# A change to a kernel

A Trainium2 kernel in Tile. Each change is traced through the code before it is run; then its result is given, and at the end why.

## The inputs

From the reference program:

~~~python
D_MODEL = 1024
BATCH = 1
SEQ = 256
DEPTH = 2
CTX_LEN = 256
GRID_W = 64
HEAD_DIM = 64
N_HEADS = 8
N_KV_HEADS = 2
GQA = N_HEADS // N_KV_HEADS
ATTN_WIDTH = N_HEADS * HEAD_DIM
KV_WIDTH = N_KV_HEADS * HEAD_DIM
WINDOW = 128
ATTN_BLOCK = 128
ATTN_SCALE = HEAD_DIM ** -0.5
ROPE_BASE = 10000.0
CONV_WIDTH = D_MODEL // 4
GM_WIDTH = D_MODEL // 4
GM_GROUPS = 4
GM_HEAD = GM_WIDTH // GM_GROUPS
CHUNK = 128
MIX_WIDTH = ATTN_WIDTH + CONV_WIDTH + GM_WIDTH
IN_WIDTH = ATTN_WIDTH + 2 * KV_WIDTH + 3 * CONV_WIDTH + 2 * GM_WIDTH
SPLIT_POINTS = (ATTN_WIDTH,
                ATTN_WIDTH + KV_WIDTH,
                ATTN_WIDTH + 2 * KV_WIDTH,
                ATTN_WIDTH + 2 * KV_WIDTH + CONV_WIDTH,
                ATTN_WIDTH + 2 * KV_WIDTH + 2 * CONV_WIDTH,
                ATTN_WIDTH + 2 * KV_WIDTH + 3 * CONV_WIDTH,
                ATTN_WIDTH + 2 * KV_WIDTH + 3 * CONV_WIDTH + GM_WIDTH)
N_GROUPS = 4
EXP_PER_GROUP = 8
TOP_K = 2
MOE_BLOCK = 128
def setup_inputs(seed=0):
    out = dict(first_inputs(seed))
    for name, value in second_inputs(seed + 1).items():
        if name != "x":
            out[name + "_2"] = value
    return out
def setup_inputs(seed=0):
    import zlib
    import numpy as np
    out = dict(_drawn_inputs(seed))
    spreads = {}
    factors = {'attn_sink': 8.0,
     'gm_bs': 5.396,
     'b_rg': 6.98,
     'b_re': 3.906,
     'swa_sinks_2': 8.0,
     'ssm_norm_w_2': 3.565,
     'norm_xq_w_2': 8.0,
     'norm_mem_w_2': 8.0}
    for name, (base, spread) in spreads.items():
        noise = np.random.default_rng([zlib.crc32(name.encode()), seed]).standard_normal(out[name].shape)
        drawn = base * np.exp(spread * noise) if base else spread * noise
        out[name] = __import__('jax').numpy.asarray(drawn.astype(out[name].dtype))
    for name, factor in factors.items():
        out[name] = (out[name] * factor).astype(out[name].dtype)
    return out
~~~

## The kernel

This version passes the check below. Parts that the changes do not touch are left out, as marked.

~~~python
import math
from collections import deque
from contextlib import ExitStack
from functools import partial
import numpy as np
import concourse.bass as bass
import concourse.tile as tile
from concourse import mybir
from concourse.bass import ds
import concourse._compat as _compat
def _warn_once_fixed(msg, *args, **kwargs):
    pass
# ... lines 13 to 24 left out
D = 1024
# ... lines 26 to 37 left out
def make_plan(caps, order):
    lists = {"b": [], "m": [], "s": []}
    p = 0
    while p < len(caps):
# ... lines 42 to 45 left out
        else:
            n = P // c
            assert caps[p:p + n] == [c] * n
            lists["m" if c == 64 else "s"].append((c, list(range(p, p + n)), 0))
            p += n
    groups, blocks, stages = [], [], []
    for i, pat in enumerate(order):
        ids = list(range(len(groups), len(groups) + len(pat)))
        groups += [lists[ch].pop(0) for ch in pat]
        blocks.append(ids)
        seq = [(z, g) for z in "ABC" for g in ids]
        if i == 0:
            a, b = ids
            seq = [("A", a), ("B", a), ("A", b), ("C", a), ("B", b), ("C", b)]
        stages += [(i, z, g) for z, g in seq]
    assert not any(lists.values())
    return groups, blocks, stages
def constants():
    f = np.float32
    i = np.arange(P)
    out = {}
    ident = np.eye(P, dtype=f)
    tri = np.concatenate([(i[:, None] <= i[None, :]).astype(f), np.ones((P, 384), f)], 1)
    mA = np.where(i[None, :] > i[:, None], f(NEG), f(0))
    mB = np.where(i[None, :] < i[:, None], f(NEG), f(0))
    mC = np.where(i[None, :] <= i[:, None], f(NEG), f(0))
    sel2 = np.zeros((P, 2), f)
    for j in range(4):
        sel2[32 * j, 0] = 1
        sel2[32 * j + 1, 1] = 1
    iota = np.tile(np.arange(256, dtype=f), (P, 1))
    rcol = np.stack([i, i % 64, i % 32, i + 128], 1).astype(f)
    w4 = np.tile(np.array([4, 3, 2, 1], f), (P, 1))
    w8 = np.tile(np.arange(8, 0, -1).astype(f), (P, 1))
    col = np.stack([31 - i + np.where(i < NSTATIC, 1 << 20, 0), i], 1).astype(f)
    cap4 = np.tile(np.array(CAPS[4], f), (P, 1))
    cap2 = np.tile(np.array(CAPS[2], f), (P, 1))
    out["cst_a"] = np.concatenate([ident, sel2, iota, rcol, w4, w8, col, cap4, cap2], 1)
    out["cst_m"] = np.concatenate([mA, mB, mC, tri], 1)
    def rot(half):
        r = np.zeros((P, P), f)
        for k in range(P):
            if k % (2 * half) < half:
                r[k, k + half] = -1
            else:
                r[k, k - half] = 1
        return r.T.copy()
    dup = [np.zeros((P, P), f) for _ in range(2)]
    for q in range(2):
        for m in range(P):
            dup[q][64 * q + m % 64, m] = 1
    freqs = (np.float32(10000.0) ** (-np.arange(16, dtype=f) / f(16))).astype(f)
    t = np.arange(S)
    row, colp = (t // 64).astype(f), (t % 64).astype(f)
    ang = np.zeros((P, S), f)
    for d in range(P):
        pos = row if d % 64 < 32 else colp
        ang[d] = pos * freqs[d % 16]
    out["cst_1"] = np.concatenate([rot(16), dup[0], dup[1], np.cos(ang), np.sin(ang)], 1)
    inv = (f(1.0) / (f(10000.0) ** (np.arange(0, 64, 2, dtype=f) / f(64)))).astype(f)
    ang2 = np.zeros((P, S), f)
    for d in range(P):
        ang2[d] = t.astype(f) * inv[d % 32]
    out["cst_2"] = np.concatenate([rot(32), dup[0], dup[1], np.cos(ang2), np.sin(ang2)], 1)
    return {k: np.ascontiguousarray(v, dtype=f) for k, v in out.items()}
def row_b(ap, n):
    return bass.AP(tensor=ap.tensor, offset=ap.offset, ap=[[0, P], [1, n]])
class Stream:
    UNIT = 2048
    def __init__(self, nc):
        self.nc = nc
        self.free = {}
        self.q, self.ready, self.n = deque(), deque(), 0
# ... lines 119 to 124 stand in the diff
        self.q.append((fn, level))
        self.pump()
    def pump(self):
        while self.q:
            fn, level = self.q[0]
            lv = [i for i in range(level, -1, -1) if self.free.get(i)]
            if not lv:
                return
            self.q.popleft()
            slot = self.free[lv[0]].popleft()
            t = slot[0].tile([P, self.UNIT], F32, name=f"wu{self.n}", tag=slot[1], bufs=1)
            self.n += 1
            fn(t)
            self.ready.append((t, slot))
    def get(self):
        assert self.ready, "stream empty"
# ... lines 141 to 147 stand in the diff
        for k0 in range(0, ks, per):
            kk = min(per, ks - k0)
            def fn(t, k0=k0, kk=kk):
                with queue or ExitStack():
                    i = (self.nc.gpsimd if queue else self.nc.sync).dma_start(
                        t[:, :kk * n].rearrange("p (k f) -> p k f", k=kk),
                        src[k0 * P:(k0 + kk) * P].rearrange("(k p) f -> p k f", p=P)).ins
                if not queue:
                    self.last = i
            self.push(fn, level)
    def push_ex(self, src, reg, k0, per, n):
        def fn(t):
            r = reg()
            self.last = self.nc.sync.dma_start(
                t[:, :per * n].rearrange("p (k f) -> p k f", k=per),
                src[ds(r, 1), k0 * P:(k0 + per) * P, :].rearrange("o (k p) f -> p (o k) f", p=P)).ins
        self.push(fn, 2)
    def get_kn(self, ks, n):
        per = self.UNIT // n
        units, views = [], []
        for k0 in range(0, ks, per):
            u = self.get()
            units.append(u)
            for k in range(min(per, ks - k0)):
                views.append(u[0][:, k * n:(k + 1) * n])
        return views, units
class Pair:
    def __init__(self, hi, lo):
        self.hi, self.lo = hi, lo
    def __getitem__(self, ix):
# ... lines 178 to 183 stand in the diff
        self.uid = 0
        self.modT, self.bada, self.plans = {}, {}, {}
    def rpool(self, name):
        return self.tc.tile_pool(name=name, bufs=1, side="right")
    def nm(self, s):
        self.uid += 1
        return f"{s}_{self.uid}"
    def ev(self, out, in_, scale=None, bias=None, eng=None):
        nc = self.nc
        n = in_.free_size()
        if eng is None:
            eng = "act" if self.ld["act"] <= self.ld["dve"] else "dve"
        self.ld[eng] += n + 150
        if eng == "act":
            if scale is None and bias is None:
                nc.scalar.copy(out, in_)
            else:
                nc.scalar.activation(out, in_, AF.Identity, scale=1.0 if scale is None else scale,
                                     bias=0.0 if bias is None else bias)
        else:
            if scale is None and bias is None:
                nc.vector.tensor_copy(out, in_)
            elif bias is None:
                nc.vector.tensor_scalar(out, in_, scale, None, op0=OP.mult)
            else:
                nc.vector.tensor_scalar(out, in_, scale, bias, op0=OP.mult, op1=OP.add)
    def pt(self, tag="mm", shape=None, dt=F32):
        return self.ps.tile(shape or [P, 512], dt, name=self.nm("ps" + tag), tag=tag,
                            bufs={"mm": 4, "t": 2, "s": 2}[tag])
    def mm(self, out, lhsT, rhs, start, stop):
        return self.nc.tensor.matmul(out, lhsT, rhs, start=start, stop=stop).ins
    def mm3(self, out, lhsT, rhs, start, stop):
        self.mm(out, lhsT.hi, rhs.hi, start, False)
        self.mm(out, lhsT.hi, rhs.lo, False, False)
        return self.mm(out, lhsT.lo, rhs.hi, False, stop)
    def pair(self, pool, shape, name, bufs=1):
        return Pair(*(pool.tile(shape, F32R, name=self.nm(name + z), tag=name + z, bufs=bufs) for z in "hl"))
    def split(self, out, src, eng="dve", hi_eng="act"):
        if hi_eng == "act":
            self.nc.scalar.copy(out.hi, src)
        else:
            self.nc.vector.tensor_copy(out.hi, src)
        e = self.nc.vector if eng == "dve" else self.nc.gpsimd
        e.tensor_tensor(out.lo, src, out.hi.bitcast(F32), op=OP.subtract)
        self.ld["act" if hi_eng == "act" else "dve"] += src.free_size() + 150
        if eng == "dve":
            self.ld["dve"] += src.free_size() + 150
    def get_split(self, n=256):
        ws = self.ws
        u = ws.get()
        if self.wsp:
            p = self.pair(self.wsp, [P, ws.UNIT], "wsplit", bufs=2)
        else:
            p = Pair(*(self.wb.tile([P, ws.UNIT], F32R, name=self.nm("wsplit"), tag=f"ws1_{self.wbi + z}", bufs=1)
                       for z in range(2)))
            self.wbi = 2 - self.wbi
        self.split(p, u[0], eng="dve")
        ws.done([u])
        return [p[:, k * n:(k + 1) * n] for k in range(ws.UNIT // n)]
    def tr(self, out, in_):
        n = in_.shape[0]
        self.nc.tensor.transpose(out, in_, self.ident[0:n, 0:n])
    def setup(self, es):
        nc, tc = self.nc, self.tc
        a = self.a
        cp = es.enter_context(tc.tile_pool(name="const", bufs=1))
        self.cp = cp
        crow = cp.tile([16, P], F32, name="crow")
        nc.sync.dma_start(crow[0:8, :], a["c"].rearrange("o (k p) -> (o k) p", p=P))
        nc.sync.dma_start(crow[8:16, :], a["c_ctx"].rearrange("(k p) -> k p", p=P))
        ca = cp.tile([P, a["cst_a"].shape[1]], F32, name="cst_a_sb")
# ... lines 255 to 279 left out
        with self.rpool("cst_tmp") as tp:
# ... lines 281 to 301 left out
    def ln_norm(self, pool, mv):
# ... lines 303 to 307 left out
        nb = pool.tile([P, 1], F32, name=self.nm("nb"), tag="nb", bufs=4)
        nc.vector.tensor_scalar(nb, mv[:, 0:1], rs, -1.0, op0=OP.mult, op1=OP.mult)
        return rs, nb
# ... lines 311 to 319 left out
    def push_cols(self, w, c0, c1, level=0):
        for c in range(c0, c1, 256):
            self.ws.push_kn(w[:, c:c + 256], KD, 256, level)
    def push_ada(self, l, n0, n1, level=0):
        for n in range(n0, n1):
            self.ws.push_kn(self.a["w_ada"][l][:, n * 512:(n + 1) * 512], KD, 512, level)
# ... lines 326 to 332 left out
    def ada_chunk(self, l, n, pool):
        nc = self.nc
        ps = self.pt("mm")
        w, units = self.ws.get_kn(KD, 512)
# ... lines 337 to 339 left out
        self.ws.done(units)
# ... lines 341 to 404 left out
    def softmax_pair(self, pool, sps, nk, scale, sink, P_out):
# ... lines 406 to 412 left out
        if sink is not None:
# ... lines 414 to 416 left out
            es = sm("es")
            nc.vector.tensor_tensor(es, sink, m, op=OP.subtract)
            nc.scalar.activation(es, es, AF.Exp)
# ... lines 420 to 429 left out
        if sink is not None:
            nc.vector.tensor_tensor(den, den, es, op=OP.add)
# ... lines 432 to 434 left out
    def gqa_attention(self, pool, qT, kdup, v, q0, keys, masks, sinkB, scale, out, gate=None, more=None):
# ... lines 436 to 441 left out
        for kv in range(2):
            PT = pool.tile([P, nk, 2, 2, P], F32, name=self.nm("PT"), tag="PT", bufs=1)
            for cc in range(2):
                c = 2 * kv + cc
                sps = []
                for par in range(2):
# ... lines 448 to 451 left out
                    sps.append(ps)
# ... lines 453 to 459 left out
                self.softmax_pair(pool, sps, nk * P, scale, None if sinkB is None else sinkB[:, 2 * c:2 * c + 2],
# ... lines 461 to 475 left out
        if gate is None:
# ... lines 477 to 481 left out
    def block1_layer(self, l, acc, hT, fill, after):
        nc, tc, a = self.nc, self.tc, self.a
        last = l == 1
        NT = 2 if last else 4
        N = NT * P
        es = ExitStack()
        e2 = ExitStack()
        mp = e2.enter_context(tc.tile_pool(name=f"mix{l}", bufs=1))
        mixT = mp.tile([P, KD, N], F32, name=f"mixT{l}")
        pq = nc.scalar if last else nc.sync
        wr = mp.tile([P, KD, 36], F32, name=f"wr{l}")
        pq.dma_start(wr[:, :, 0:4], a["w_rg"][l].rearrange("(k p) f -> p k f", p=P))
        pq.dma_start(wr[:, :, 4:36], a["w_re"][l].rearrange("(k p) f -> p k f", p=P))
        br = mp.tile([P, 36], F32, name=f"br{l}")
        pq.dma_start(br[:, 0:4], row_b(a["b_rg"][l], 4))
        pq.dma_start(br[:, 4:36], row_b(a["b_re"][l], 32))
        lgc, lbc = (self.rows_to_cols(mp, a[n][l].rearrange("(k p) -> k p", p=P), KD, n, pq)
                    for n in ("ln1_g", "ln1_b"))
        self.dense_in(l, last, NT, hT, fill, mixT)
        if l == 0:
            self.wb, self.wbi = self.wb_es.enter_context(self.rpool("wb")), 0
            self.ws.add(1, self.wb, self.SLOTS[1])
        else:
            self.hT1_es.close()
        mid = None
        if last:
            self.km = self.s2_es.enter_context(self.rpool("km"))
# ... lines 509 to 515 left out
        lp = es.enter_context(self.rpool(f"lp{l}"))
        logits = lp.tile([P, NT, 36], F32, name=f"logits{l}")
        tok = self.pair(es.enter_context(self.rpool(f"tokp{l}")), [P, NT, D], f"tok{l}")
        G2 = lp.tile([P, 1 if last else 2, D], F32, name=f"G2_{l}")
        def slots2():
            self.ws.add(2, es.enter_context(self.rpool(f"wc{l}")), self.SLOTS[2][l])
# ... lines 522 to 524 left out
        self.dense_out(l, last, NT, acc, mixT, wr, br, lgc, lbc, logits, tok, G2, mid)
        e2.close()
        if last:
            self.sp2 = self.s2_es.enter_context(tc.tile_pool(name="b2s", bufs=1))
        else:
            slots2()
        self.moe(l, NT, lp, tok, logits, acc, G2)
        self.ws.drop(2)
        es.close()
        after()
    def dense_in(self, l, last, NT, hT, fill, mixT):
# ... lines 536 to 538 left out
        with ExitStack() as es:
            dp = es.enter_context(self.rpool(f"din{l}"))
# ... lines 541 to 545 left out
            if hT is None:
                pre = []
                self.wsp = es.enter_context(tc.tile_pool(name=f"wsp{l}", bufs=1))
# ... lines 549 to 553 left out
            with self.rpool(f"att{l}") as ap_:
# ... lines 555 to 611 left out
                for c in range(2):
                    cc = dp.tile([P, N], F32, name=self.nm("cc"), tag="cc" if c else "cc0", bufs=1)
                    self.ev(cc, self.fm(w, c, hT, 0, N))
                    ccs.append(cc)
# ... lines 616 to 665 left out
    def push_dense(self, l, level):
# ... lines 667 to 675 left out
        self.ws.push_kn(self.a["w_out"][l][:, 0:512], KD, 512, level)
    def dense_out(self, l, last, NT, acc, mixT, wr, br, lgc, lbc, logits, tok, G2, mid):
# ... lines 678 to 681 left out
        with tc.tile_pool(name=f"dout{l}", bufs=1) as dp:
# ... lines 683 to 721 left out
            def g2():
# ... lines 723 to 725 left out
                self.bcast(dp, [G2[:, w_, :] for w_ in range(nw)], cols2.rearrange("p w k -> p (w k)"))
            for h in range(2):
                wo, units = self.ws.get_kn(KD, 512)
                c = slice(h * 512, (h + 1) * 512)
                for t in range(NT):
# ... lines 731 to 733 left out
                    r = acc[t][:, c]
# ... lines 735 to 743 left out
                    pl = self.pt("s")
                    for k in range(4):
                        last_mm = self.mm(pl[:, :36], zT[:, k, :], wrA[:, who[t], 4 * h + k, :], k == 0, k == 3)
                    self.pe_marks = [last_mm] * 4
                    if h == 0:
                        nc.vector.tensor_copy(logits[:, t, :], pl[:, :36])
                    if h:
                        self.dense_out_tail(l, t, dp, acc, sts[t], A[:, who[t], :], B[:, who[t], :], lin[:, :, who[t], :],
                                            lg, lb, pl, logits, tok, t == NT - 1)
                        if t == NT - 1:
                            self.ws.done(units)
                        for ll, n in self.ADA_OUT[l][1 + t]:
                            self.ada_chunk(ll, n, dp)
                if h == 0:
                    self.ws.done(units)
# ... lines 759 to 767 left out
    def dense_out_tail(self, l, t, dp, acc, st, A, B, lin, lg, lb, pl, logits, tok, end):
        nc = self.nc
        z = acc[t]
        mv = dp.tile([P, 2], F32, name=self.nm("bnmv"), tag="bnmv", bufs=4)
        nc.vector.bn_aggr(mv, st)
        rs, nb = self.ln_norm(dp, mv)
        o = logits[:, t, :]
        nc.vector.tensor_tensor(o, o, pl[:, :36], op=OP.add)
        sh = dp.tile([P, 36], F32, name=self.nm("lsh"), tag="lsh", bufs=2)
        nc.vector.scalar_tensor_tensor(sh, lin[:, 0, :], nb, lin[:, 1, :], op0=OP.mult, op1=OP.add)
        nc.vector.scalar_tensor_tensor(o, o, rs, sh, op0=OP.mult, op1=OP.add)
        nc.scalar.activation(z, z, AF.Identity, scale=rs, bias=nb)
        hx = dp.tile([P, D], F32, name=self.nm("hx"), tag="hx", bufs=2)
        for h in range(2):
# ... lines 782 to 785 left out
            self.split(tok[:, t, c], hx[:, c])
        nc.gpsimd.tensor_tensor(z, z, lg, op=OP.mult)
        nc.gpsimd.tensor_tensor(z, z, lb, op=OP.add)
    def route(self, pool, lg, NT, M, gate):
        nc = self.nc
        n = [0]
        def tl(*shape):
            n[0] += 1
            return pool.tile([P] + list(shape), F32, name=self.nm("rt"), tag=f"rt{n[0]}", bufs=1)
# ... lines 795 to 809 left out
        es = tl(NT, 4, 8)
        nc.vector.tensor_tensor(es, lg[:, :, 4:36].rearrange("p t (g e) -> p t g e", g=4),
                                ohg[:, :, :, None].to_broadcast([P, NT, 4, 8]), op=OP.mult)
        el = tl(NT, 8)
        nc.vector.reduce_sum(el, es.rearrange("p t g e -> p t e g"), axis=AX.X)
# ... lines 815 to 843 left out
    def plan(self, pool, rp, NT, M, gate):
# ... lines 845 to 847 left out
        def tl(shape, name, dt=F32, p=rp):
            return p.tile(shape, dt, name=self.nm(name))
# ... lines 850 to 913 left out
    def units(self, NT, stages, groups, reg):
        for l, _, z, g in stages:
            w, ps_, base = groups[g]
            if base:
                continue
            src, ks, n = {"A": ("w1", 8, 512), "B": ("w3", 8, 512), "C": ("w2", 4, 1024)}[z]
            per = Stream.UNIT // n
            for k0 in range(0, ks, per):
                for p in ps_:
                    self.ws.push_ex(self.a[src][l], reg(p), k0, per, n)
    def static_units(self, l, NT):
        for h in range(2):
            if h:
                self.ws.push_kn(self.a["w_out"][l][:, 512:D], KD, 512, 1)
            for chunks in self.ADA_OUT[l][h:] if h else self.ADA_OUT[l][:1]:
                for ll, n in chunks:
                    self.push_ada(ll, n, n + 1, 1)
        for ll, n in self.ADA_RT[l]:
            self.push_ada(ll, n, n + 1, 1)
        if not l:
            self.static_experts(l, NT)
    def static_experts(self, l, NT):
        if l:
            for c in range(0, D, 256):
                self.ws.push_kn(self.a["w_mk_2"][0][:, c:c + 256], KD, 256, 1, self.tc.issue_after(self.bc_last))
        groups, blocks, stages = self.plans[NT] = make_plan(CAPS[NT], ORDER[NT])
        n = 0
        while all(p < NSTATIC for p in groups[stages[n][2]][1]):
            n += 1
        self.nstatic = n
        self.units(NT, [(l, *x) for x in stages[:n]], groups, lambda p: lambda: p)
    def moe(self, l, NT, lp, tok, logits, acc, G2):
        nc, tc, a = self.nc, self.tc, self.a
        groups, blocks, stages = self.plans[NT]
        with (self.rpool if NT == 2 else lambda n: tc.tile_pool(name=n, bufs=1))(f"rt{l}") as rp:
            M = rp.tile([P, NT, NE], F32, name=f"M{l}")
            gate = rp.tile([P, NT, NE], F32, name=f"gate{l}")
            for ll, n in self.ADA_RT[l]:
                self.ada_chunk(ll, n, rp)
            gates = self.route(rp, logits, NT, M, gate)
            gates()
            pl = self.plan(lp, rp, NT, M, gate)
        idx = pl["idx"]
        regs = {}
        def reg(p):
            def get():
                if p not in regs:
                    regs[p] = nc.sync.value_load(idx[0:1, p:p + 1], min_val=0, max_val=NE - 1)
                return regs[p]
            return get
        self.units(NT, [(l, *x) for x in stages[self.nstatic:]], groups, reg)
        self.after_experts(l)
        if l:
            self.k0 = self.km.tile([P, KD, S], F32, name="mkT0", tag="K0", bufs=1)
            self.k0w = [self.ws.get_kn(KD, 256) for u in range(4)]
            self.mem_k0(self.mT, self.k0, [0, 1])
        self.moe_main(l, NT, pl, tok, acc, G2)
    def affine(self, tp):
        nc, a = self.nc, self.a
        mod = self.modT[1]
        A, B = self.aff = [self.cp.tile([P, KD, 2], F32, name=f"aff_{z}") for z in "ab"]
        lg, lb = (self.rows_to_cols(tp, a[n][0].rearrange("(k p) -> k p", p=P), KD, n) for n in ("ln2_g", "ln2_b"))
        nc.vector.tensor_tensor(A, mod[:, 1], lg[:, :, None].to_broadcast([P, KD, 2]), op=OP.mult)
        nc.vector.tensor_tensor(B, mod[:, 1], lb[:, :, None].to_broadcast([P, KD, 2]), op=OP.mult)
        nc.vector.tensor_tensor(B, B, mod[:, 0], op=OP.add)
    def after_experts(self, l):
        if l == 0:
            self.push_ada(1, 6, 8, 1)
            self.push_dense(1, 1)
        else:
            for i in range(2):
                self.push_block2(i)
    def moe_main(self, l, NT, pl, tok, acc, G2):
        nc, tc = self.nc, self.tc
# ... lines 988 to 995 stand in the diff
                n = len(gb) * P
                G = T([P, NT, 512], "G", 1, F32R)
                pgate = self.pt("s")
                for i, (w, ps_, base) in enumerate(gb):
                    nj, p0 = len(ps_), ps_[0]
                    nc.vector.tensor_tensor(
                        G[:, :, i * P:(i + 1) * P].rearrange("p t (j w) -> p t j w", j=nj),
                        self.iota[:, base:base + w][:, None, None, :].to_broadcast([P, NT, nj, w]),
                        pl["pos"][:, :, p0:p0 + nj][:, :, :, None].to_broadcast([P, NT, nj, w]),
                        op=OP.is_equal)
                Gf = G.bitcast(F32)
                xq = []
                def step(q):
                    xt = T([P, 2, 512], "xT", 4)
                    for kk in range(2):
                        k = 2 * q + kk
                        ps = self.pt("t")
                        for t in range(NT):
                            for z, src in enumerate((tok.hi, tok.lo)):
                                self.mm(ps[:, :n], src[:, t, k * P:(k + 1) * P], G[:, t, :n],
                                        t == 0 and z == 0, t == NT - 1 and z == 1)
                        self.ev(xt[:, kk, :n], ps[:, :n])
                    xq.append(xt)
                def gates():
                    for i, (w, ps_, base) in enumerate(gb):
                        for t in range(NT):
                            for j, p in enumerate(ps_):
                                self.mm(pgate[w * j:w * (j + 1), i:i + 1],
                                        Gf[:, t, i * P + w * j:i * P + w * (j + 1)], pl["gs"][:, t, p:p + 1],
                                        t == 0, t == NT - 1)
                    gcol = T([P, 4], "gcol", 2)
                    nc.vector.tensor_copy(gcol[:, :len(gb)], pgate[:, :len(gb)])
                    return gcol
                return dict(xq=xq, step=step, gates=gates)
            def scatter(g, yh, yl, end=None):
                w, ps_, base = groups[g]
                nj, p0 = len(ps_), ps_[0]
                sel = T([32, nj, w], "sel", 2, F32R)
                nc.gpsimd.tensor_copy(sel, self.ident[0:32, p0:p0 + nj][:, :, None].to_broadcast([32, nj, w]))
                pp = self.pt("s")
                self.mm(pp[:, :N], sel.rearrange("p j w -> p (j w)"), pl["posS"], True, True)
                Sm = T([P, N], "S", 1, F32R)
                ci = {128: 0, 64: 1, 32: 2}[w] if not base else 3
                nc.vector.tensor_scalar(Sm, pp[:, :N], self.rcol[:, ci:ci + 1], None, op0=OP.is_equal)
                for t in range(NT):
                    for h in range(2):
                        c = slice(h * 512, (h + 1) * 512)
                        ps = self.pt("mm")
                        self.mm(ps, Sm[:, t * P:(t + 1) * P], yh[h], True, False)
                        self.mm(ps, Sm[:, t * P:(t + 1) * P], yl[h], False, True)
                        y = T([P, 512], "yg", 3 if NT == 4 else 2)
                        nc.vector.tensor_tensor(y, ps, G2[:, who[t], c], op=OP.mult)
                        e = nc.gpsimd if h or not end else nc.vector
                        e.tensor_tensor(acc[t][:, c], acc[t][:, c], y, op=OP.add)
                    if end and t % 2:
                        end(t - 1)
                        end(t)
            W, sil, hTs = {}, {}, {}
            shared = [g + 1 < len(groups) and groups[g + 1][1] == groups[g][1] for g in range(len(groups))]
            def get(z, g, kh):
                w, ps_, base = groups[g]
                if not base:
                    W[z, ps_[0], kh] = [self.ws.get() for _ in ps_]
                return W[z, ps_[0], kh]
            def release(z, g, kh):
                if not shared[g]:
                    self.ws.done(W.pop((z, groups[g][1][0], kh)))
            cur = prep(0)
            for q in range(4):
                cur["step"](q)
# ... lines 1066 to 1072 stand in the diff
                w, ps_, base = groups[g]
                nj = len(ps_)
# ... lines 1075 to 1080 stand in the diff
                    cur, nb = nxt, b
                if z in "AB":
                    ps = self.pt("mm")
                    for k in range(KD):
                        if k % 4 == 0:
                            u = get(z, g, k // 4)
                        for j in range(nj):
                            self.mm(ps[w * j:w * (j + 1), :], cur["xq"][k // 2][:, k % 2, s0 + w * j:s0 + w * (j + 1)],
                                    u[j][0][:, (k % 4) * 512:(k % 4 + 1) * 512], k == 0, k == KD - 1)
                        if k % 4 == 3:
                            release(z, g, k // 4)
                    if z == "A":
                        sil[g] = T([P, 512], "sil", 5)
                        nc.scalar.activation(sil[g], ps, AF.Silu)
                    else:
                        nc.vector.tensor_tensor(sil[g], sil[g], ps, op=OP.mult)
# ... lines 1097 to 1103 stand in the diff
                            self.params2_load(self.sp2)
                        if self.small:
                            with tc.issue_after(self.ws.last):
                                for _ in range(min(4, len(self.small))):
                                    self.small.popleft()()
# ... lines 1109 to 1114 stand in the diff
                    self.tr(tp[:, f * P:(f + 1) * P], h_[:, f * P:(f + 1) * P])
                hT = T([P, 4, P], "hT", 2)
                self.ev(hT.rearrange("p f s -> p (f s)"), tp)
                if not any(zz == "B" and bb == b for bb, zz, _ in stages[si:]) and b + 1 < len(blocks):
                    if not any(zz == "C" and bb == b and not any(z3 == "B" and b3 == b for b3, z3, _ in stages[x:])
                               for x, (bb, zz, _) in enumerate(stages[:si])):
                        nxt = prep(b + 1)
                    if len(nxt["xq"]) < 4:
                        nxt["step"](len(nxt["xq"]))
                yps = [self.pt("mm"), self.pt("mm")]
                for k in range(4):
                    if k % 2 == 0:
                        u = get(z, g, k // 2)
                    for h in range(2):
                        for j in range(nj):
                            self.mm(yps[h][w * j:w * (j + 1), :], hT[:, k, w * j:w * (j + 1)],
                                    u[j][0][:, (k % 2) * 1024 + h * 512:(k % 2) * 1024 + (h + 1) * 512],
                                    k == 0, k == 3)
                    if k % 2 == 1:
                        release(z, g, k // 2)
                if late is not None:
                    scatter(*late)
                yh, yl = [], []
                gc = gcol[:, i:i + 1]
                for h in range(2):
                    a_ = T([P, 512], f"yh{h}", 1, F32R)
                    nc.scalar.activation(a_, yps[h], AF.Copy, scale=gc)
                    b_ = T([P, 512], f"yl{h}", 1, F32R)
                    nc.vector.scalar_tensor_tensor(b_, yps[h], gc, a_.bitcast(F32), op0=OP.mult, op1=OP.subtract)
                    yh.append(a_)
                    yl.append(b_)
                late = (g, yh, yl)
            scatter(*late, end=lambda t: self.ln_z(mp, acc[t]))
    def fallback(self, l, NT, pl, tok, acc, G2, T):
        nc, tc, a = self.nc, self.tc, self.a
        n = NT * NE
        fv = nc.values_load(pl["flag"][0:1, 0:1], min_val=0, max_val=1)
        with tc.If(fv > 0):
            sm = T([P, 512], "yg", 3 if NT == 4 else 2)
            v3 = lambda i: sm[:, i * n:(i + 1) * n].rearrange("p (t e) -> p t e", t=NT)
            ov, oe, ove = (v3(i) for i in range(3))
            cur, col, g = sm[:, 3 * n:3 * n + 1], sm[:, 3 * n + 32:3 * n + 64], sm[:, 3 * n + 64:3 * n + 64 + NT]
            nc.vector.tensor_tensor(ov, pl["pos"], self.cap[NT][:, None, :].to_broadcast([P, NT, NE]), op=OP.is_ge)
            nc.vector.tensor_tensor(ov, ov, pl["gs"], op=OP.mult)
            ovT = T([P, NT * P], "S", 1)
            ps = self.pt("mm")
            for t in range(NT):
                self.tr(ps[0:32, t * P:(t + 1) * P], ov[:, t, :])
            nc.vector.tensor_copy(ovT[0:32, :], ps[0:32, :NT * P])
            ps = self.pt("s")
            for t in range(NT):
                self.mm(ps[:, t * 32:(t + 1) * 32], ovT[0:32, t * P:(t + 1) * P], pl["permT"], True, True)
            nc.vector.tensor_copy(sm[:, 2 * n:3 * n], ps[:, :n])
            nc.vector.memset(cur, 0.0)
            with tc.For_i(0, NE, 1) as e:
                nc.vector.tensor_scalar(col, self.iota[:, 0:NE], cur, None, op0=OP.is_equal)
                nc.vector.tensor_tensor(oe, ove, col[:, None, :].to_broadcast([P, NT, NE]), op=OP.mult)
                nc.vector.reduce_sum(g, oe, axis=AX.X)
                nc.vector.tensor_scalar(cur, cur, 1.0, None, op0=OP.add)
                def product(src, k, c, lhs, ps, first, last):
                    w = T([P, 512], "hT", 2)
                    nc.sync.dma_start(w, a[src][l][ds(e, 1), k * P:(k + 1) * P, c].rearrange("o p f -> p (o f)"))
                    for t in range(NT):
                        tp = self.pt("t")
                        self.tr(tp[:, 0:P], lhs(t))
                        xT = T([P, 512], "yh0", 1)[:, 0:P]
                        nc.scalar.copy(xT, tp[:, 0:P])
                        self.mm(ps[t], xT, w, first, last)
                hs = []
                for src in ("w1", "w3"):
                    ps = [self.pt("mm") for t in range(NT)]
                    for k in range(KD):
                        def rows(t):
                            c = slice(k * P, (k + 1) * P)
                            hx = T([P, 512], "yl0", 1)[:, 0:P]
                            nc.vector.tensor_tensor(hx, tok.hi.bitcast(F32)[:, t, c], tok.lo.bitcast(F32)[:, t, c], op=OP.add)
                            return hx
                        product(src, k, slice(0, 512), rows, ps, k == 0, k == KD - 1)
                    for t in range(NT):
                        if src == "w1":
                            hs.append(T([P, 512], "sil", 5))
# ... lines 1196 to 1198 left out
                for h in range(2):
# ... lines 1200 to 1203 left out
                    for t in range(NT):
                        o = acc[t][:, c]
                        y = T([P, 512], "yl1", 1)
                        nc.vector.tensor_tensor(y, ps[t], G2[:, (0, 0, 1, 1)[t], c], op=OP.mult)
                        nc.vector.scalar_tensor_tensor(o, y, g[:, t:t + 1], o, op0=OP.mult, op1=OP.add)
    def ln_z(self, pool, r):
        rs, nb = self.ln_stats(pool, r)
        self.nc.scalar.activation(r, r, AF.Identity, scale=rs, bias=nb)
    def ln2(self, l, acc):
        nc, tc, a = self.nc, self.tc, self.a
        with tc.tile_pool(name=f"ln2_{l}", bufs=1) as dp:
# ... lines 1215 to 1219 left out
            for t in range(2):
                e.tensor_tensor(acc[t], acc[t], lg, op=OP.mult)
                e.tensor_tensor(acc[t], acc[t], lb, op=OP.add)
    def square_sum(self, pool, x, out):
        n = x.shape[1]
        j = pool.tile([P, n], F32, name=self.nm("sqj"), tag=f"sqj{n}", bufs=1)
        self.nc.scalar.activation(j, x, AF.Square, accum_out=out)
    def rms_recip(self, pool, ss):
        nc = self.nc
        if ss.shape[1] > 1:
# ... lines 1230 to 1237 left out
    def norm_T(self, hT, xs, ssq, wcol):
        nc = self.nc
        with self.rpool(self.nm("ntmp")) as tp:
            dg = []
            for t in range(2):
# ... lines 1243 to 1245 left out
                dg.append(d)
# ... lines 1247 to 1279 left out
    def mem_T(self, l, mT, pool=None, wcol=None):
        nc, a = self.nc, self.a
        with ExitStack() as es:
            xp = pool or es.enter_context(self.rpool(f"memx{l}"))
# ... lines 1284 to 1288 left out
            else:
                with self.tc.issue_after(self.ws.last):
                    for t in range(2):
                        x = xp.tile([P, D], F32, name=self.nm("memx"))
                        nc.sync.dma_start(x, a["mem_2"][0, t * P:(t + 1) * P, :])
                        xs.append(x)
            for x in xs:
# ... lines 1296 to 1298 left out
                ssq.append(q)
            self.norm_T(mT, xs, ssq, self.prm[l]["nmw"] if wcol is None else wcol)
    def mem_k0(self, mT, mkT, us):
        for u in us:
            w, units = self.k0w[u]
            with self.tc.issue_after(self.pe_marks[u]) if u in [0, 1] else ExitStack():
# ... lines 1305 to 1309 left out
            self.ws.done(units)
    def mem_v0(self, mT, mv):
        for u in range(4):
            w, units = self.ws.get_kn(KD, 256)
# ... lines 1314 to 1318 left out
            self.ws.done(units)
# ... lines 1320 to 1329 left out
    def log1p_exp_neg_abs(self, pool, x, shape):
        nc = self.nc
        T = lambda n: pool.tile(shape, F32, name=self.nm(n), tag=n, bufs=1)
        e, w, ln, mk = T("lpe"), T("lpw"), T("lpl"), T("lpm")
# ... lines 1334 to 1345 left out
    def params2_load(self, sp):
        nc, a = self.nc, self.a
        self.small = deque()
        load = lambda o, i: self.small.append(lambda: nc.sync.dma_start(o, i))
# ... lines 1350 to 1352 left out
        for l in range(2):
# ... lines 1354 to 1356 left out
            for k, n in (("wmix", "norm_mix_w_2"), ("wxq", "norm_xq_w_2"), ("wssm", "ssm_norm_w_2"),
                         ("nmw", "norm_mem_w_2"), ("cw", "conv_w_2"), ("cbias", "conv_b_2")):
                src = a[n][l].rearrange("t (c p) -> (t c) p" if k == "cw" else "(k p) -> k p", p=P)
                m = src.shape[0]
# ... lines 1361 to 1378 left out
            self.prm.append(r)
# ... lines 1380 to 1410 left out
    def gates2(self, l, hT, dp):
# ... lines 1412 to 1427 left out
        b3 = lambda x: x[:, :, None, :].to_broadcast([P, 2, 3, x.shape[2]])
# ... lines 1429 to 1462 left out
    def block2_layer(self, l, xs, ssq, start):
        nc, tc = self.nc, self.tc
        r = self.prm[l]
        with ExitStack() as es:
            ma = es.enter_context(self.rpool(f"b2m{l}"))
            mixA = self.pair(ma, [P, 8, S], f"mixA{l}")
            with ExitStack() as e2:
                dp = e2.enter_context(self.rpool(f"b2d{l}"))
                eh, e3 = ExitStack(), ExitStack()
                hT = self.pair(eh.enter_context(self.rpool(f"b2h{l}")), [P, KD, S], "h2T")
# ... lines 1473 to 1476 left out
                fx = eh.enter_context(self.rpool(f"fox{l}"))
                with tc.tile_pool(name=f"swa{l}", bufs=1) as sp:
# ... lines 1479 to 1483 left out
                sp = e3.enter_context(tc.tile_pool(name=f"ssm{l}", bufs=1))
                zg, xT, more = self.ssm_proj(l, hT, sp)
# ... lines 1486 to 1488 left out
                eh.close()
                rb = dp.tile([P, 2], F32, name=f"rb{l}")
                self.ssm(l, zg, xT, gates, e2, e3, xs, mixA, rb)
                e3.close()
                em = ExitStack()
                mp = em.enter_context(tc.tile_pool(name=f"ma{l}", bufs=1))
                hT = self.pair(mp, [P, KD, S], "hqT")
                dp = e2.enter_context(self.rpool(f"b2o{l}"))
# ... lines 1497 to 1504 left out
        with em:
            self.mem_attention(l, xs, ssq, mp, hT)
# ... lines 1507 to 1541 left out
    def fox_proj(self, l, hT, dp):
# ... lines 1543 to 1555 left out
        parts = [partial(fm, u, lambda i, ps, dst=dst: self.ev(dst[:, i, :], ps)) for dst in (qT, kT) for u in range(2)]
        parts += [partial(tm, u) for u in range(2)]
        parts += [partial(fm, u, lambda i, ps: nc.scalar.activation(sg[:, i, :], ps, AF.Silu)) for u in range(2)]
        return (qT, kT, v, sg), deque(parts)
    def fox_attention(self, l, fo, c3, dp, mixT, more):
# ... lines 1561 to 1563 left out
        for qb in range(2):
# ... lines 1565 to 1567 left out
            for c in range(4):
                sps = []
                for par in range(2):
# ... lines 1571 to 1573 left out
                    sps.append(ps)
# ... lines 1575 to 1594 left out
    def ssm_proj(self, l, hT, dp):
# ... lines 1596 to 1598 left out
        xT = dp.tile([P, 12, S], F32, name=f"xT{l}")
# ... lines 1600 to 1603 left out
        def conv(u):
            w = self.get_split()
            for j in range(2):
# ... lines 1607 to 1616 left out
                nc.scalar.activation(xT[:, i, :], y, AF.Silu)
        return zg, xT, deque([partial(gate, u) for u in range(4)] + [partial(conv, u) for u in range(6)])
    def ssm(self, l, zg, xT, gates, es, e3, xs, mixA, rb):
# ... lines 1620 to 1622 left out
        mixB = self.mixB = self.pair(es.enter_context(self.rpool(f"mixB{l}")), [P, 8, S], f"mixB{l}")
        dp = e3.enter_context(self.rpool(f"ssc{l}"))
        xd = dp.tile([P, 2, D], F32, name=f"xd{l}")
        for t in range(2):
            for h in range(2):
                ps = self.pt("t")
                for k in range(4):
                    self.tr(ps[:, k * P:(k + 1) * P], xT[:, 4 * h + k, t * P:(t + 1) * P])
# ... lines 1631 to 1635 left out
        for g in range(2):
            self.tr(ps[:, g * P:(g + 1) * P], xT[:, 8 + g, 0:P])
# ... lines 1638 to 1640 left out
        for g in range(2):
# ... lines 1642 to 1644 left out
            xd2.append(x)
        cbT = dp.tile([P, 2, 2, P], F32, name=f"cbT{l}")
        ps = self.pt("t")
        for t in range(2):
            for g in range(2):
                o = (2 * t + g) * P
                self.mm(ps[:, o:o + P], xT[:, 8 + g, t * P:(t + 1) * P], xT[:, 10 + g, t * P:(t + 1) * P], True, True)
# ... lines 1652 to 1658 left out
        def decay(c):
# ... lines 1660 to 1666 left out
            M = dp.tile([P, 2, 2, P], F32, name=self.nm("dM"), tag="dM", bufs=3)
# ... lines 1668 to 1675 left out
        for c in range(8):
# ... lines 1677 to 1689 left out
            self.mm(pe[:, P:2 * P], stt[:, g, (c % 4) * P:(c % 4 + 1) * P], xT[:, 10 + g, P:S], True, True)
# ... lines 1691 to 1694 left out
            nc.vector.scalar_tensor_tensor(y, xT[:, c, :], dsk[:, c:c + 1], py[:, 0:S], op0=OP.mult, op1=OP.add)
# ... lines 1696 to 1713 left out
    def mem_attention(self, l, xs, ssq, dp, hT):
        nc = self.nc
        mkT, mv = self.kv[l]
        with ExitStack() as es:
            more = lambda h: None
            if l == 0:
                kp = es.enter_context(self.tc.tile_pool(name="mem1", bufs=1))
# ... lines 1721 to 1760 left out
            if l == 0:
                v1 = self.kp.tile([P, 2, D], F32, name="mv1", tag="mv", bufs=1)
                self.kv.append((k1, v1))
# ... lines 1764 to 1776 left out
    def block2(self, xs, out):
        nc, a, tc = self.nc, self.a, self.tc
        with ExitStack() as es:
            self.kp = es.enter_context(self.rpool("kv"))
# ... lines 1781 to 1783 left out
            with self.rpool("sq0") as qp:
# ... lines 1785 to 1790 left out
            with self.rpool("fin") as fp:
# ... lines 1792 to 1800 left out
def body(tc, a, stop=None):
    nc = tc.nc
    k = Kern(tc, a)
    with ExitStack() as es:
        k.dr = es.enter_context(tc.tile_pool(name="dr", bufs=1, space=DRAM))
        k.ps = es.enter_context(tc.tile_pool(name="ps", bufs=1, space=PSUM))
        wp = es.enter_context(tc.tile_pool(name="wp", bufs=1))
        k.ws = Stream(nc)
        k.wb_es, k.hT1_es = ExitStack(), ExitStack()
        k.s2_es = es.enter_context(ExitStack())
        k.setup(es)
        k.ws.add(0, wp, k.SLOTS[0])
        k.push_ada(0, 0, 4)
        xp = es.enter_context(tc.tile_pool(name="xp", bufs=1))
        acc = [xp.tile([P, D], F32, name=f"xs{t}") for t in range(2)]
        ec = ExitStack()
        cp = ec.enter_context(tc.tile_pool(name="xc", bufs=1))
        acc += [cp.tile([P, D], F32, name=f"cs{t}") for t in range(2)]
        for i, n in enumerate(("x", "x", "ctx", "ctx")):
            nc.sync.dma_start(acc[i], a[n][0, (i % 2) * P:(i % 2 + 1) * P, :])
        k.push_dense(0, 0)
        def fill0(hT, pre):
            with k.rpool("xin") as xp:
                raw = xp.tile([P, KD, 512], F32, name="xraw")
                for n in range(4):
                    k.ada_chunk(0, n, xp)
                    if n == 3:
                        pre.append(k.get_split())
                    if n < 2:
                        k.raw_T(raw, acc[2 * n:2 * n + 2], n)
# ... lines 1831 to 1835 left out
        def after0():
            p = k.hT1_es.enter_context(k.rpool("hT1p"))
            hT = nxt["hT"] = k.pair(p, [P, KD, 512], "hT1")
            k.wsp = k.hT1_es.enter_context(k.rpool("wsp1"))
            with tc.tile_pool(name="aff", bufs=1) as tp:
                nxt["pre"] = []
                for c in range(2):
                    k.transposed_mod(tp, hT, acc[2 * c:2 * c + 2], *k.aff, c)
                    k.ada_chunk(1, 6 + c, tp)
                nxt["pre"] = [k.get_split() for i in range(2)]
            k.ln2(0, acc)
        k.block1_layer(0, acc, None, fill0, after0)
        ec.close()
        if stop == "l0":
            for t in range(2):
                nc.sync.dma_start(a["out"][t * P:(t + 1) * P, :], acc[t])
            return
        k.block1_layer(1, acc[:2], nxt["hT"], nxt["pre"], lambda: k.ln2(1, acc))
        k.ws.drop(1)
        if stop == "l1":
            k.s2_es.close()
            for t in range(2):
                nc.sync.dma_start(a["out"][t * P:(t + 1) * P, :], acc[t])
            return
        k.block2(acc[:2], a["out"])
        k.s2_es.close()
        k.wb_es.close()
# ... lines 1863 to 1867 left out
def kernel(**inputs):
# ... lines 1869 to 1874 left out
    for name, v in host.items():
        arrays[f"in_{name}_dram"] = v
        aps[name] = nc.dram_tensor(f"in_{name}_dram", v.shape, mybir.dt.from_np(v.dtype), kind="ExternalInput").ap()
# ... lines 1878 to 1882 left out
~~~

## The check

Each version is built for the chip and then run in the instruction-level simulator with its race detector on. The run must end, and the outputs must be finite and agree with the reference within bounds. A version can fail by a data race, a semaphore race, a deadlock, NaN or inf, wrong values, a read of memory that it has not written, or a refusal by the build. The simulator fills memory that was never written with NaN and refuses most reads of bytes that still belong to an earlier tile. Tile gives a tile its slot at its first write; tiles of one tag take their slots in the order in which the code first writes them, while other ready work may be reordered; a deadlock over slots is found when the kernel is built.

## Change 1, to the kernel above

~~~diff
--- before.py
+++ after.py
@@ -119,6 +119,9 @@
     def add(self, level, pool, slots):
         self.free[level] = deque((pool, f"ws{level}_{i}", level) for i in range(slots))
         self.pump()
+    def extra(self, pool, slots):
+        self.free[2].extend((pool, f"wsx_{i}", None) for i in range(slots))
+        self.pump()
     def drop(self, level):
         del self.free[level]
     def push(self, fn, level):
@@ -141,7 +144,8 @@
         return self.ready.popleft()
     def done(self, units):
         for _, slot in units:
-            self.free[slot[2]].append(slot)
+            if slot[2] is not None:
+                self.free[slot[2]].append(slot)
         self.pump()
     def push_kn(self, src, ks, n, level=0, queue=None):
         per = self.UNIT // n
@@ -178,6 +182,7 @@
         return Pair(self.hi[ix], self.lo[ix])
 class Kern:
     SLOTS = (4, 4, {0: 2, 1: 3})
+    EXTRA = 2
     def __init__(self, tc, a):
         self.tc, self.nc, self.a = tc, tc.nc, a
         self.ld = {"act": 0.0, "dve": 0.0}
@@ -988,8 +993,11 @@
         N = NT * P
         groups, blocks, stages = self.plans[NT]
         who = (0, 0, 1, 1)[:NT]
-        with tc.tile_pool(name=f"moeb{l}", bufs=1) as mp, tc.tile_pool(name=f"moe{l}", bufs=1) as mp0:
-            T = lambda shape, tag, bufs, dt=F32: (mp0 if tag in ("xT", "G", "gcol") else mp).tile(
+        with ExitStack() as es, tc.tile_pool(name=f"moe{l}", bufs=1) as mp0:
+            ex = ExitStack()
+            self.ws.extra(ex.enter_context(self.rpool(f"wx{l}")), self.EXTRA)
+            mp = None
+            T = lambda shape, tag, bufs, dt=F32: (mp0 if tag in ("xT", "G", "gcol", "sil", "hT") else mp).tile(
                 shape, dt, name=self.nm(tag), tag=tag, bufs=bufs)
             def prep(b):
                 gb = [groups[g] for g in blocks[b]]
@@ -1066,7 +1074,6 @@
             gcol = cur["gates"]()
             if l:
                 self.mem_k0(self.mT, self.k0, [2, 3])
-            self.fallback(l, NT, pl, tok, acc, G2, T)
             late = None
             nb = 0
             for si, (b, z, g) in enumerate(stages):
@@ -1075,6 +1082,8 @@
                 i = blocks[b].index(g)
                 s0 = i * P
                 if b != nb:
+                    if not nb:
+                        self.fallback(l, NT, pl, tok, acc, G2, T)
                     for q in range(len(nxt["xq"]), 4):
                         nxt["step"](q)
                     gcol = nxt["gates"]()
@@ -1097,7 +1106,7 @@
                     if late is not None:
                         scatter(*late)
                         late = None
-                    if l == 0 and si == 4:
+                    if l == 0 and si == 7:
                         self.affine(mp)
                     if l:
                         if si == 0:
@@ -1109,6 +1118,9 @@
                             if not self.small:
                                 self.block2_prepare()
                     continue
+                if mp is None:
+                    ex.close()
+                    mp = es.enter_context(self.rpool(f"moeb{l}"))
                 h_ = sil.pop(g)
                 tp = self.pt("t")
                 for f in range(4):
~~~

### Trace

1. Hunks in order.
- `Stream.extra` appends slots `(pool, "wsx_i", None)` to `free[2]` and pumps.
- `done` no longer returns a slot whose level is `None`.
- `EXTRA = 2` gives two tiles of 2048 fp32 each, 16 KiB per partition in all.
- `moe_main` opens `wx{l}` on the right, sets `mp = None`, and moves tags `sil` and `hT` to `mp0`. The other tags (`sel`, `S`, `yg`, `yh0`, `yh1`, `yl0`, `yl1`) stay with `mp`.
- `fallback` moves from before the stage loop to the first stage with `b != nb` and `nb == 0`.
- `affine(mp)` moves from `si == 4` to `si == 7`.
- `mp` is opened on the right at the first C stage, after `ex.close()`.

2. `extra` and `done`. For l=0 the levels hold 4, 4 and 2 slots, ten in all. `push_ex` uses level 2, so `pump` may take any of them. With the expert queue long, all ten are filled when `moe_main` starts, and the two extra slots become units 11 and 12. For l=1 there are 11 slots, of which `k0w` still holds two (entries 2 and 3), so the extras become units 10 and 11. A used extra slot comes back as `None` and is never appended again, so no later tile is made in the closed pool by `pump`.

3. Are the extra units consumed before `ex.close()`? The first block's order is A a, B a, A b, C a. A and B each take two units per expert, so the units read before the first C number 2·nj_a + 2·nj_a + 2·nj_b. With nj = 2 in both groups that is 12, exactly enough for l=0, and 12 ≥ 11 for l=1. With nj = 1 it would be 6 or fewer, and a unit would be read after its pool closed. `CAPS` and `ORDER` are in omitted lines, so this stays open; the constant 2 fits 10 + 2 = 12.

4. Is `mp` used while it is `None`? The T lambda closes over the variable `mp`, so it sees the later assignment. Before the first C, `prep(0)` uses `G`, `xT` and `gcol`, all in `mp0`. Stages A and B use `sil`, in `mp0`. `scatter` needs `late`, which is set only at the end of a C stage. At si=3, `mp` is opened before `hT` and `yh0`. `params2_load` uses `self.sp2`, not `mp`. No use of `None` follows from the printed lines.

5. Pool stacking: `wx` is the newest right pool when it closes, since no printed line of the loop opens another right pool before si=3; `block2_prepare` is left out. `mp0` is on the left, so closing it before the right-hand `mp` disturbs no stack. The tags left in `mp` include four of 2 KiB for `yh*`/`yl*`, `S` at 2 KiB and `yg` at 6 KiB, about the size of the 16 KiB just freed. The total of the right side cannot be formed.

6. `affine` at si=7: block 0 has six stages, 0 to 5. Stage 6 is the first A of block 1, and stage 7 is a second A or, with one group, a B. Both pass through the `z in "AB"` branch. `mp` exists by then. `self.aff` is first read in `after0`, after the MoE. This closes.

7. `fallback`: is it reached while anything of block 0 is unfinished? Block 0 runs by hand:
- si=3, C a: `late = (a, yh, yl)`.
- si=4, B b: `scatter(*late)`, then `late = None`.
- si=5, C b: `late` is None on entry, four tiles with tags `yh0`, `yl0`, `yh1`, `yl1` are written, and `late = (b, yh, yl)`.
- si=6, first stage of block 1: `b != nb` holds with `nb = 0`, so `fallback(...)` is traced. Only further down, in the A/B branch, comes `if late is not None: scatter(*late)`.

There are at least two blocks: 32 experts in groups of at most four need eight groups or more, and block 0 has exactly two (`a, b = ids`). The call is therefore certain.

8. Which slots does the fallback take? `product` writes `T([P, 512], "yh0", 1)`, `rows` writes `T([P, 512], "yl0", 1)`, and the last part writes `T([P, 512], "yl1", 1)`. Each tag has one buffer in `mp`, and each is held by the tile of group b in `late`. Those tiles are read by the two matmuls in `scatter`, `self.mm(ps, Sm[...], yh[h], True, False)` and its `yl[h]` partner, which the code writes after the fallback. The fallback's `yh0` cannot get its slot until those matmuls have finished.

9. Can the scheduler lift the scatter ahead of the fallback? The scatter matmuls read `Sm = T([P, N], "S", 1, F32R)`. The fallback's `ovT = T([P, NT * P], "S", 1)` has the same tag and one buffer and is written earlier in the code, so `ovT` takes the slot first. `ovT` lies inside `tc.If(fv > 0)`, which is scheduled as one unit. The cycle is: the If block needs the `yh0` slot; that slot needs the late scatter's matmuls; they need `Sm`; `Sm` needs the `S` slot after `ovT`, which is inside the If block. Even if the If were divisible, the scatter's `y` of tag `yg` and its add into `acc[t]` are also ordered after the fallback's. The shape is the same for l=0 and l=1.

10. Does the flag's value matter? `fv` is read at run time, while slots are assigned to both paths when the kernel is built. A zero flag does not remove the block. In the earlier placement `late` was not yet set, so none of these tags had a live tile.

11. Other tiles used by the moved fallback. `sil` has five buffers and block 0's entries were popped, so at most four (NT) new ones fit. `hT` has two, both finished. `gcol` and `xT` of block 0 have no use left inside it. For `mm` in PSUM the four buffers have no pending reader, since group b's `yps` were evacuated at si=5. Those do not add a fault.

12. Weighing. The cycle over `yh0`/`yl0`/`yl1` against `S` at si=6 is certain on every schedule. The early close of `wx` with units unread is only possible, and depends on omitted constants that appear to fit. Space on the right is also unproved. The forecast is that the scheduler finds a deadlock over tile slots while building layer 0.

Verdict before the run: it deadlocks (chance of passing: 5 in 100).

### Result

The version deadlocked.

~~~text
DeadlockException: Deadlock detected!
Tile G_888_4034 (needed by I-4036, InstTensorTensor from kernel.py::1009) is waiting for a slot of tag 'G' of pool 'moe0' (bufs=1); all of that tag's slots are held by G_516_2817.
Tile sel_936_4289 (needed by I-4290, InstTensorCopy from kernel.py::1042) is waiting for a slot of tag 'sel' of pool 'moeb0' (bufs=2); all of that tag's slots are held by sel_851_3807, sel_906_4173.
Tile yl0_537_2993 (needed by I-2952, BassTileConditionalBlock from kernel.py::1164) is waiting for a slot of tag 'yl0' of pool 'moeb0' (bufs=1); all of that tag's slots are held by yl0_524_2932.
If the tiles on a line above must be live at the same time, raise bufs= for their tag or give some of them another tag.
  line 1891, in kernel: with tile.TileContext(nc, schedule_with_timeline_sim=True) as tc:
~~~

## Trying a fix

Steps 8 and 9 found it: the fallback's `yl0_537`, needed by conditional block I-2952, waits for the one `yl0` slot of `moeb0`, held by `late`'s `yl0_524`. The `G` and `sel` lines are likely knock-ons. The repair writes `late`'s scatter before the moved fallback.

~~~diff
--- before.py
+++ after.py
@@ -1084,4 +1084,6 @@
                 if b != nb:
                     if not nb:
+                        scatter(*late)
+                        late = None
                         self.fallback(l, NT, pl, tok, acc, G2, T)
                     for q in range(len(nxt["xq"]), 4):
~~~

At si=6 the scatter now takes `S` before `ovT` and reads `yh0`, `yl0`, `yh1` and `yl1` before the If block asks for the slots of `yh0`, `yl0` and `yl1`, in both layers; the later A branch then finds `late` as None. The scatter adds no tile. Remaining risk: space on the right side, registers held across the moved If block, or a unit of `wx` read after its close, all resting on left-out lines. The trace reached the scheduler, which favours passing. Chance of passing: 82 in 100.

The patched version passed the check.

The pass confirms that writing the deferred scatter before the fallback clears the deadlock in both layers; it was not run on a chip. The patch cures the fault and leaves the fallback at the first stage of block 1, where the change put it. It gives up the code order in which that scatter followed block 1's remaining steps, gates and first A matmuls. No hunk was tested alone.

## Why change 1 failed

The deciding rule is the given one: tiles of one tag are first written in code order, and a new tile waits until the last use of the tile that holds its slot. Every reader of the old tile must therefore be able to run before the new tile's first write. Before the change the fallback stood ahead of the stage loop, where `late` was not yet set, so none of its tags in `mp` had a live tile.

On a chip. The build stops while the instructions are being ordered, so no program exists and nothing reaches a chip.

On a chip. The build stops while the instructions are being ordered, so no program exists and nothing reaches a chip.

The trace in hindsight. Steps 7 to 9 decided it, and they hold. The message names `yl0`, which `rows` takes before `product` takes `yh0`; step 8 lists both. Step 3 rested on the left-out `CAPS` and `ORDER`: 2·1 + 2·1 + 2·4 = 12 units against 10 + 2 slots. The patched version keeps `EXTRA = 2` and `ex.close()`, so its pass settles that doubt, and the unproved right-side space in step 5, for the check. Step 11's `sil` count still holds after the repair: the fallback runs before block 1's first `sil` tile, so its at most four tiles fit the five buffers.

To carry over. When code that writes new tiles of a tag is moved, list the tiles of that tag that a deferred step still holds at the new place. If those and the new tiles need more slots than the tag has, check that the last readers of the held tiles can run without waiting for the moved code.
